# One hybrid transformer layer: two feed-forward blocks around two attention kinds

A Trainium2 kernel in raw Bass, and a series of changes to it. Each change is traced through the code, then its result is given.

The kernel keeps a 1024-wide residual for 576 tokens in `res` and runs a gated feed-forward block, value and rotary query/key projections, two kinds of attention, an output projection, a second feed-forward block and a final norm. The sync engine streams weight blocks into four `raw` slots; Activation and Vector split each block into `w_hi` and `w_lo`, and the tensor engine sums three products per block in the banks of `acc`. Activation also computes the exponentials, square roots and high parts, Vector the maxima, low parts and evacuations, and GpSimd the sums of squares and the rotary adds. The attention part follows a static list `EVENTS` that the tensor, Activation and Vector engines walk. Order between engines, and between most dependent instructions of one engine, comes from counting semaphores such as `block_used`, `split_ready`, `rope_done`, `scores_done` and `ssq_added`.

## The inputs

The reference program's inputs, by name, type and shape:

~~~text
x_prompt: float32 [1, 512, 1024]
x_sample: float32 [1, 64, 1024]
cache_a_k: float32 [1, 1, 128, 2, 64]
cache_a_v: float32 [1, 1, 128, 2, 64]
cache_b_k: float32 [1, 1, 512, 8, 64]
cache_b_v: float32 [1, 1, 512, 4, 128]
ffn1_norm: float32 [1, 1024]
ffn1_w_gate: float32 [1, 1024, 2816]
ffn1_w_up: float32 [1, 1024, 2816]
ffn1_w_down: float32 [1, 2816, 1024]
mix_norm: float32 [1, 1024]
w_in: float32 [1, 1024, 2304]
attn_sinks: float32 [1, 8]
lambda_q1: float32 [1, 64]
lambda_k1: float32 [1, 64]
lambda_q2: float32 [1, 64]
lambda_k2: float32 [1, 64]
subln_norm: float32 [1, 128]
w_out: float32 [1, 1024, 1024]
ffn2_norm: float32 [1, 1024]
ffn2_w_gate: float32 [1, 1024, 2816]
ffn2_w_up: float32 [1, 1024, 2816]
ffn2_w_down: float32 [1, 2816, 1024]
final_norm: float32 [1024]
~~~

## The kernel

This version passes the check below. Parts that the changes do not touch are left out, as marked.

~~~python
import concourse.bass as bass
import numpy as np
from concourse import mybir
from contextlib import ExitStack
FP32 = mybir.dt.float32
FP32R = mybir.dt.float32r
ALU = mybir.AluOpType
ACT = mybir.ActivationFunctionType
AX = mybir.AxisListType
P = 128
D_MODEL, D_FF = 1024, 2816
SEQ, DEC = 512, 64
TOK = SEQ + DEC
HALF = TOK // 2
CHUNK, HEAD = 64, 64
PAST, A_PAST = 512, 128
KD = D_MODEL // P
KF = D_FF // P
KF_HALF = KF // 2
PAIRS = 4
B_HEADS = 4
SEQ_TILES = SEQ // P
TOK_TILES = SEQ_TILES + 1
V_COLS = 640
V_HALF = V_COLS // 2
V_K = KD // 2
SLOT = KF_HALF * P
RAW_SLOTS, SPLIT_SLOTS = 4, 2
EPS = 1e-6
NEG = -1e30
SCALE = HEAD ** -0.5
LAM_INIT = 0.2
BANK = 512
TILES = ["ka", "qa0", "qa1", "qa2", "qa3"] + [f"{n}b{h}" for h in range(B_HEADS) for n in "kq"]
V_BLOCKS = 4
FFN_BLOCKS = 2 * KF + 2 * KD
W_V = FFN_BLOCKS
W_TILES = W_V + V_BLOCKS
W_OUT = W_TILES + len(TILES)
W_FFN2 = W_OUT + KD
BLOCKS = W_FFN2 + FFN_BLOCKS
def block_width(w):
    if W_V <= w < W_TILES:
        return V_K * V_HALF
    for first in (0, W_FFN2):
        if first + 2 * KF <= w < first + FFN_BLOCKS:
            return KF_HALF * P
    return KD * P
# ... lines 49 to 55 left out
    def fill(n):
        for _ in range(n):
            if done[0] < len(TILES) * KD:
                events.append(("k", done[0] // KD, done[0] % KD))
                done[0] += 1
    def need(n):
        kind, t, _ = units[n]
        last = TILES.index(f"qa{t}" if kind[0] == "A" else f"qb{t}")
        while done[0] < (last + 1) * KD:
            fill(1)
# ... lines 66 to 91 left out
UNITS, ROUNDS, EVENTS = make_schedule()
def hybrid_step(nc, a, o):
    stack = ExitStack()
    with stack:
        def sb(name, shape, dt=FP32, where=stack):
            return where.enter_context(nc.sbuf_tensor(name, shape, dt))
        def sem(name):
            return stack.enter_context(nc.semaphore(name))
# ... lines 100 to 117 left out
            def am(name, shape, dt=FP32):
                return sb(name, shape, dt, att_mem)
# ... lines 120 to 151 left out
        acc = stack.enter_context(nc.psum_tensor("acc", [P, 8, BANK], FP32))
        NORM_BANK = 4
# ... lines 154 to 208 left out
        def norms_u(phase):
            return KD * phase
        T_BANK, O_BANK = 6, 7
        V_BANK = [4, 5, 6, 7, 0]
        def tile_users(b):
            name = TILES[b]
            return [n for n, u in enumerate(UNITS) if u[0] != "L" and (
                name == "ka" and u[0][0] == "A" or name == f"qa{u[1]}" and u[0][0] == "A"
                or name[1] == "b" and int(name[2]) == u[1] and u[0][0] == "B")]
# ... lines 218 to 227 left out
        copy_count = {n: i + 1 for i, n in enumerate(b_order)}
        def mix_tile(n):
            return UNITS[n][1] + (PAIRS if UNITS[n][0] == "L" else 0)
        def pair(n):
            return 2 + 2 * (order_at[n] % 2)
        def wait_scores_banks(pe, n):
            if order_at[n] < 2:
                return
            former = bank_order[order_at[n] - 2]
            if UNITS[former][0] == "L":
                pe.wait_ge(mix_ready, mix_count[former])
            else:
                pe.wait_ge(exp_done, score_at[former] + 1)
        @block.sync
        def _(sp):
            def load_block(base, i, per, j, src, width, first=False):
                w = base + per * i + j
                slot = (base + j) % RAW_SLOTS
                if not first:
                    sp.wait_ge(split_ready, w - RAW_SLOTS + 1)
                sp.dma_start(raw[slot][:, 0:width], src).then_inc(raw_in[slot], 16)
            sp.dma_start(gains[:], a["gains"]).then_inc(gains_in, 16)
            sp.dma_start(res[:, 0:4, :], a["x"][:, 0:4, :]).then_inc(x_in[0], 16)
            for w in range(RAW_SLOTS):
                if w == 2:
                    sp.dma_start(res[:, 4:8, :], a["x"][:, 4:8, :]).then_inc(x_in[1], 16)
                load_block(w, 0, 0, 0, a["w1gu"][w // 2, :, w % 2, :], KD * P, first=True)
            def ffn_loads(base, gu, dn, first):
                with sp.Fori(first, KF // 2) as i:
                    for j in range(4):
                        load_block(base, i, 4, j, a[gu][2 * i + j // 2, :, j % 2, :], KD * P)
                with sp.Fori(0, KD // 2) as i:
                    for j in range(4):
                        load_block(base + 2 * KF, i, 4, j, a[dn][2 * i + j // 2, :, j % 2, :], KF_HALF * P)
            ffn_loads(0, "w1gu", "w1d", 1)
            for c in range(V_BLOCKS):
                load_block(W_V + c, 0, 0, 0, a["w_v"][c], V_K * V_HALF)
            sp.wait_ge(block_used, FFN_BLOCKS)
            sp.dma_start(ident[:], a["ident"]).then_inc(consts_in, 16)
            sp.dma_start(trig[:], a["trig"]).then_inc(consts_in, 16)
            sp.dma_start(small[:], a["small"]).then_inc(consts_in, 16)
            for b in range(len(TILES)):
# ... lines 270 to 276 left out
                if b == 3:
                    sp.wait_ge(rope_done, 1)
                    sp.wait_ge(v_out, 2 * TOK_TILES)
                    sp.dma_start(o["ak_p"], k_a[:, SEQ - A_PAST:SEQ]).then_inc(kv_stored, 16)
                    sp.wait_ge(cache_in, 64)
                    sp.dma_start(o["ak_s"], k_all_a[:, DEC:A_PAST + DEC]).then_inc(kv_stored, 16)
                    sp.dma_start(o["av_p"], v_new[:, SEQ_TILES - 1, 0:P]).then_inc(kv_stored, 16)
                    sp.dma_start(o["av_s"][0:DEC, :], v_past_a[DEC:A_PAST, :]).then_inc(kv_stored, 16)
                    sp.dma_start(o["av_s"][DEC:A_PAST, :], v_new[0:DEC, SEQ_TILES, 0:P]).then_inc(kv_stored, 16)
                    sp.dma_start(o["bv_p"], v_new[:, 0:SEQ_TILES, P:V_COLS]).then_inc(kv_stored, 16)
                    sp.dma_start(o["bv_s"], v_new[0:DEC, SEQ_TILES, P:V_COLS]).then_inc(kv_stored, 16)
                if b >= 8 and b % 2 == 0:
                    h = (b - 8) // 2
                    sp.wait_ge(rope_done, TILES.index(f"kb{h}") + 1)
                    sp.dma_start(o["bk_p"][h], k_b[:, h % 2, :]).then_inc(k_stored[h], 16)
            for i in range(KD):
                load_block(W_OUT + i, 0, 0, 0, a["w_out"][i], KD * P)
                if i == 2:
                    sp.wait_ge(rope_done, len(TILES))
                    h = B_HEADS - 1
                    sp.dma_start(o["bk_p"][h], k_b[:, h % 2, :]).then_inc(k_stored[h], 16)
                    sp.dma_start(o["bk_s"], k_all_b[:, :, PAST:PAST + DEC]).then_inc(kv_stored, 16)
            ffn_loads(W_FFN2, "w2gu", "w2d", 0)
            for d in range(KD):
                sp.wait_ge(y_ready, d + 1)
                sp.dma_start(o["y"][:, d, :], res[:, d, :]).then_inc(y_stored, 16)
            sp.wait_ge(y_stored, 16 * KD)
            sp.wait_ge(kv_stored, KV_STORES)
            for h in range(B_HEADS):
                sp.wait_ge(k_stored[h], 16)
        @block.tensor
        def _(pe):
            def block_ready(w):
                pe.wait_ge(split_ready, w + 1)
            def feature_products(bank, slot, k_in_slot, hi, lo, k, first, last):
                col = k_in_slot * P
                for n, (w_part, x_part) in enumerate(((w_hi, hi), (w_hi, lo), (w_lo, hi))):
                    for t in range(2):
                        m = nc.tensor.matmul(acc[:, bank + t, 0:HALF], w_part[slot][:, col:col + P],
                                             x_part[:, k, t * HALF:(t + 1) * HALF],
                                             start=first and n == 0, stop=last and n == 2)
                return m
            def norm_sums(norm, bank):
                pe.wait_ge(ssq_added, KD * (norm + 1))
                for t in range(2):
                    m = nc.tensor.matmul(acc[:, bank + t, 0:HALF], ones[:], ssq[:, t * HALF:(t + 1) * HALF],
                                         start=True, stop=True)
                m.then_inc(sum_done, 1)
            def gate_up(base, i, ffn, peeled):
                for j in range(2):
                    for part in range(2):
                        q = 2 * j + part
                        block_ready(base + 4 * i + q)
                        bank = 2 * q
                        if not peeled or i > 0:
                            pe.wait_ge((g_out, u_out)[part], KF * ffn + 2 * i + j - 1)
                        elif j == 1 and part == 0:
                            pe.wait_ge(rms_done, NORMS_BEFORE[ffn] + 1)
                        for k in range(KD):
                            if peeled and q == 0:
                                pe.wait_ge(u_ready, norms_u(2 * ffn) + k + 1)
                            m = feature_products(bank, (base + q) % SPLIT_SLOTS, k, u_hi, u_lo, k,
                                                 k == 0, k == KD - 1)
                        m.then_inc(block_used, 1)
                        if peeled and q == 0:
                            norm_sums(2 * ffn, NORM_BANK)
            def ffn(base, ffn_no):
                gate_up(base, 0, ffn_no, True)
                with pe.Fori(1, KF // 2) as i:
                    gate_up(base, i, ffn_no, False)
                down = base + 2 * KF
                def down_pair(i, peeled):
                    for j in range(2):
                        if not peeled:
                            pe.wait_ge(res_ready, DOWNS_BEFORE[ffn_no] + 2 * i + j - 1)
                        for c in range(2):
                            q = 2 * j + c
                            block_ready(down + 4 * i + q)
                            for kk in range(KF_HALF):
                                k = c * KF_HALF + kk
                                if peeled and j == 0:
                                    pe.wait_ge(h_ready, KF * ffn_no + k + 1)
                                m = feature_products(2 * j, (down + q) % SPLIT_SLOTS, kk, h_hi, h_lo, k,
                                                     k == 0, k == KF - 1)
                            m.then_inc(block_used, 1)
                pe.wait_ge(u_out, KF * ffn_no + KF - 1)
                down_pair(0, True)
                with pe.Fori(1, KD // 2) as i:
                    down_pair(i, False)
            pe.wait_ge(set_up, 2)
            ffn(0, 0)
            for c in range(2):
                for kc in range(2):
                    w = W_V + 2 * c + kc
                    block_ready(w)
                    for tt in range(TOK_TILES):
                        n_tok = P if tt < SEQ_TILES else DEC
                        if kc == 0:
                            if c == 1:
                                pe.wait_ge(v_out, tt + 1)
                            elif tt == TOK_TILES - 1:
                                pe.wait_ge(res_ready, KD - 1)
                        for k in range(V_K):
                            kg = V_K * kc + k
                            if c == 0 and tt == 0:
                                pe.wait_ge(u_ready, norms_u(1) + kg + 1)
                            tok = slice(tt * P, tt * P + n_tok)
                            for n, (x_part, w_part) in enumerate(((u_hi, w_hi), (u_hi, w_lo), (u_lo, w_hi))):
                                m = nc.tensor.matmul(
                                    acc[0:n_tok, V_BANK[tt], 0:V_HALF], x_part[:, kg, tok],
                                    w_part[w % SPLIT_SLOTS][:, k * V_HALF:(k + 1) * V_HALF],
                                    start=kg == 0 and n == 0, stop=kg == KD - 1 and n == 2)
                        if kc == 1 and tt < TOK_TILES - 1:
                            m.then_inc(v_done, 1)
                    m.then_inc(block_used, 1)
                    if c == 0 and kc == 0:
                        norm_sums(1, 2)
                        for tt in range(TOK_TILES):
                            n_tok = P if tt < SEQ_TILES else DEC
                            m = nc.tensor.matmul(acc[0:n_tok, 1, tt:tt + 1], ssq[:, tt * P:tt * P + n_tok],
                                                 ones[:, 0:1], start=True, stop=True)
                        m.then_inc(sum_done, 1)
            def scores(n):
                kind, t, i = UNITS[n]
                bank = pair(n)
                names = ("ka", f"qa{t}") if kind[0] == "A" else (f"kb{t}", f"qb{t}")
                pe.wait_ge(rope_done, max(TILES.index(x) for x in names) + 1)
                wait_scores_banks(pe, n)
                if n == 0:
                    pe.wait_ge(v_out, 2 * TOK_TILES)
                if kind in ("As", "Bs"):
                    pe.wait_ge(cache_in, 64)
                if kind == "A":
                    for e in range(2):
                        rows = slice(HEAD * e, HEAD * e + HEAD)
                        for qi in range(2):
                            tile = 2 * i + qi
                            first = max(tile - 1, 0)
                            m = nc.tensor.matmul(
                                acc[:, bank + e, 256 * qi + (P if tile == 0 else 0):256 * (qi + 1)],
                                q_a[rows, t % 2, tile * P:(tile + 1) * P], k_a[rows, first * P:(tile + 1) * P],
                                start=True, stop=True)
                elif kind == "As":
                    m = nc.tensor.matmul(acc[:, bank, 0:A_PAST + DEC], q_diag[:, TILES.index(f"qa{t}") % 2, :],
                                         k_all_a[:], start=True, stop=True)
                elif kind == "B":
                    for e in range(2):
                        rows = slice(HEAD * e, HEAD * e + HEAD)
                        m = nc.tensor.matmul(acc[:, bank + e, 0:(i + 1) * P], q_b[rows, t % 2, i * P:(i + 1) * P],
                                             k_b[rows, t % 2, 0:(i + 1) * P], start=True, stop=True)
                else:
                    for c in range(2):
                        m = nc.tensor.matmul(acc[:, bank + c, 0:HALF], q_diag[:, TILES.index(f"qb{t}") % 2, :],
                                             k_all_b[:, t, c * HALF:(c + 1) * HALF], start=True, stop=True)
                m.then_inc(scores_done, 1)
            def transposes(r):
                n, part = ROUNDS[r]
# ... lines 434 to 492 left out
            def heads_back(n):
                h = UNITS[n][1]
                wait_scores_banks(pe, n)
                pe.wait_ge(ob_ready, h + 1)
                bank = pair(n)
                for tt in range(SEQ_TILES):
                    nc.tensor.transpose(acc[:, bank, tt * P:(tt + 1) * P], o_b[:, h % 2, tt, :], ident[:])
                nc.tensor.transpose(acc[:, bank + 1, 0:DEC], o_b[0:DEC, h % 2, SEQ_TILES, :],
                                    ident[0:DEC, 0:DEC]).then_inc(ob_turned, 1)
            for event in EVENTS:
                if event[0] == "k":
                    _, b, k = event
                    if k == 0:
                        block_ready(W_TILES + b)
                        if b == 0:
                            pe.wait_ge(v_out, 2 * TOK_TILES)
                            pe.wait_ge(rms_done, 3)
                        else:
                            pe.wait_ge(x_out, b)
                    m = feature_products(0, (W_TILES + b) % SPLIT_SLOTS, k, u_hi, u_lo, k, k == 0, k == KD - 1)
                    if k == KD - 1:
                        m.then_inc(block_used, 1)
                elif event[0] == "S":
                    scores(event[1])
# ... lines 517 to 522 left out
            for d in range(KD):
                block_ready(W_OUT + d)
                bank = 2 * (d % 2)
                if d >= 2:
                    pe.wait_ge(res_ready, KD + d - 1)
                elif d == 0:
                    pe.wait_ge(x_out, len(TILES))
                else:
                    pe.wait_ge(exp_done, len(score_order))
                    pe.wait_ge(mix_ready, mix_count[bank_order[-1]])
                for k in range(KD):
                    if d == 0:
                        pe.wait_ge(mix_ready, max(c for n, c in mix_count.items() if mix_tile(n) == k))
                    m = feature_products(bank, (W_OUT + d) % SPLIT_SLOTS, k, mix_hi, mix_lo, k, k == 0, k == KD - 1)
                m.then_inc(block_used, 1)
            pe.wait_ge(res_ready, 2 * KD)
            ffn(W_FFN2, 1)
            norm_sums(3, NORM_BANK)
        @block.scalar
        def _(act):
            def hi_part(w, width, w_static):
                act.wait_ge(raw_in[w_static % RAW_SLOTS], 16 * arrivals(w, w_static))
                if w_static >= SPLIT_SLOTS:
                    act.wait_ge(block_used, w - SPLIT_SLOTS + 1)
                nc.scalar.activation(w_hi[w_static % SPLIT_SLOTS][:, 0:width],
                                     raw[w_static % RAW_SLOTS][:, 0:width], ACT.Copy).then_inc(hi_ready, 1)
            def arrivals(w, w_static):
                if isinstance(w, int):
                    return w // RAW_SLOTS + 1
                return w_static // RAW_SLOTS + 1 + w.iteration
            class Later:
                def __init__(self, first, i):
                    self.first, self.iteration = first, i
                def __sub__(self, n):
                    return self.first - n + 4 * self.iteration
            def square(d):
                act.wait_ge(ssq_added, square.before + d)
                nc.scalar.activation(sq[:], res[:, d, :], ACT.Square).then_inc(sq_ready, 1)
            def rms(count, bank):
                act.wait_ge(sum_done, count + 1)
                nc.scalar.activation(rrow[:, :].rearrange("p (t n) -> p t n", t=2), acc[:, bank:bank + 2, 0:HALF],
                                     ACT.Sqrt, scale=1.0 / D_MODEL, bias=eps[:, 0:1]).then_inc(rms_done, 1)
            def u_hi_part(norm, d):
                nc.scalar.activation(u_hi[:, d, :], res[:, d, :], ACT.Copy,
                                     scale=gains[:, norm, d:d + 1]).then_inc(uhi_ready, 1)
            def static_wait():
                act.wait_ge(gains_in, 16)
            act.wait_ge(gains_in, 16)
            act.wait_ge(set_up, 2)
            for d in range(KD):
                act.wait_ge(x_in[d // 4], 16)
                u_hi_part(0, d)
                if d == 0:
# ... lines 576 to 580 left out
            def gate_up(base, i, ffn_no, last=False):
                for j in range(2):
                    for part in range(2):
                        q = 2 * j + part
                        w_static = base + q + 2
                        w = Later(w_static, i) if not isinstance(i, int) else w_static + 4 * i
                        width = block_width(w) if isinstance(w, int) else KD * P
                        hi_part(w, width, w_static)
                        if part == 0:
                            if isinstance(i, int) and i == 0 and j == 0:
                                rms(NORMS_BEFORE[ffn_no], NORM_BANK)
                            act.wait_ge(g_out, KF * ffn_no + 2 * i + j + 1)
                            nc.scalar.activation(gate[:], gate[:], ACT.Silu).then_inc(silu_done, 1)
                        else:
                            act.wait_ge(h_full, KF * ffn_no + 2 * i + j + 1)
                            static_wait()
                            nc.scalar.activation(h_hi[:, 2 * i + j, :], up[:], ACT.Copy).then_inc(hhi_ready, 1)
            def residual_next(norm, d, count):
                act.wait_ge(res_ready, count + d + 1)
                act.wait_ge(ssq_added, KD * norm + d)
                static_wait()
                if norm < 3:
                    nc.scalar.activation(u_hi[:, d, :], res[:, d, :], ACT.Copy,
                                         scale=gains[:, norm, bass.ds(d, 1)]).then_inc(uhi_ready, 1)
                nc.scalar.activation(sq[:], res[:, d, :], ACT.Square).then_inc(sq_ready, 1)
            def ffn(base, ffn_no):
                gate_up(base, 0, ffn_no)
                with act.Fori(1, KF // 2 - 1) as i:
                    gate_up(base, i, ffn_no)
                gate_up(base, KF // 2 - 1, ffn_no)
                down = base + 2 * KF
                def down_pair(i):
                    for j in range(2):
                        for c in range(2):
                            w_static = down + 2 * j + c + 2
                            w = Later(w_static, i) if not isinstance(i, int) else w_static + 4 * i
                            if not isinstance(w, int) or w < BLOCKS:
                                hi_part(w, block_width(w) if isinstance(w, int) else SLOT, w_static)
                        residual_next(2 * ffn_no + 1, 2 * i + j, DOWNS_BEFORE[ffn_no])
                with act.Fori(0, KD // 2 - 1) as i:
                    down_pair(i)
                down_pair(KD // 2 - 1)
            ffn(0, 0)
            for c in range(2):
                for kc in range(2):
                    w = W_V + 2 * c + kc
                    hi_part(w + 2, block_width(w + 2), w + 2)
                    if c == 0 and kc == 0:
                        rms(1, 2)
                        act.wait_ge(sum_done, 3)
                        nc.scalar.activation(r_tok[:, 0, 0:SEQ_TILES], acc[:, 1, 0:SEQ_TILES], ACT.Sqrt,
                                             scale=1.0 / D_MODEL, bias=eps[:, 0:1])
# ... lines 633 to 695 left out
            def outputs(r):
                n, part = ROUNDS[r]
                kind, t, i = UNITS[n]
                if kind == "A" and part == 0:
                    return
                act.wait_ge(o_done, r + 1)
                if kind[0] == "A":
                    to = slice(256 * i, 256 * (i + 1)) if kind == "A" else slice(SEQ, TOK)
                    nc.scalar.activation(mix_hi[:, t, to], acc[:, O_BANK, 0:to.stop - to.start],
                                         ACT.Copy).then_inc(mixhi_ready, 1)
                else:
                    tt = SEQ_TILES if kind == "Bs" else i
                    n_tok = DEC if kind == "Bs" else P
                    if t >= 2:
                        act.wait_ge(ob_turned, t - 1)
                    nc.scalar.activation(o_b[0:n_tok, t % 2, tt, :], acc[0:n_tok, O_BANK, 0:P],
                                         ACT.Copy).then_inc(o_copied, 1)
                    m = None
            def root(n):
                h = UNITS[n][1]
                act.wait_ge(ss_ready, TOK_TILES * (h + 1))
                nc.scalar.activation(ss_o[:, 1, h % 2, 0:TOK_TILES], ss_o[:, 0, h % 2, 0:TOK_TILES], ACT.Sqrt,
                                     scale=1.0 / P, bias=eps[:, 0:1]).then_inc(ss_root, 1)
            def mix_hi_b(n):
                h = UNITS[n][1]
                act.wait_ge(ob_turned, h + 1)
                act.wait_ge(coef_ready, 1)
                bank = pair(n)
                nc.scalar.activation(mix_hi[:, PAIRS + h, 0:SEQ], acc[:, bank, :], ACT.Copy, scale=lam[:, 6:7])
                nc.scalar.activation(mix_hi[:, PAIRS + h, SEQ:TOK], acc[:, bank + 1, 0:DEC], ACT.Copy,
                                     scale=lam[:, 6:7]).then_inc(mixhi_ready, 1)
            for event in EVENTS:
                if event[0] == "k" and event[2] == KD - 1:
                    w = W_TILES + event[1]
                    hi_part(w + 2, block_width(w + 2), w + 2)
                elif event[0] == "S":
                    exps(event[1])
                elif event[0] == "T":
                    copy_turned(event[1])
# ... lines 735 to 746 left out
        def _(dve):
            chain = [0]
            def then(ins):
                chain[0] += 1
                ins.then_inc(dv, 1)
                dve.wait_ge(dv, chain[0])
            def lo_part(w, width, w_static):
                dve.wait_ge(hi_ready, w + 1)
                nc.vector.tensor_tensor(w_lo[w_static % SPLIT_SLOTS][:, 0:width], raw[w_static % RAW_SLOTS][:, 0:width],
                                        w_hi[w_static % SPLIT_SLOTS][:, 0:width].bitcast(FP32),
                                        ALU.subtract).then_inc(split_ready, 1)
            def u_lo_part(norm, d):
                nc.vector.scalar_tensor_tensor(out=u_lo[:, d, :], in0=res[:, d, :], scalar=gains[:, norm, bass.ds(d, 1)],
                                               in1=u_hi[:, d, :].bitcast(FP32), op0=ALU.mult,
                                               op1=ALU.subtract).then_inc(u_ready, 1)
            nc.vector.memset(ones[:], 1.0).then_inc(set_up, 1)
            nc.vector.memset(eps[:], EPS).then_inc(set_up, 1)
            dve.wait_ge(gains_in, 16)
# ... lines 765 to 769 left out
            def halves(t):
                return t.rearrange("p (t n) -> p t n", t=2)
            def gate_up(base, i, ffn_no):
                for j in range(2):
                    f = 2 * i + j
                    for part in range(2):
                        q = 2 * j + part
                        w = base + 4 * i + q + 2
                        lo_part(w, block_width(w) if isinstance(w, int) else KD * P, base + q + 2)
                        bank = 2 * q
                        dve.wait_ge(block_used, w - 1)
                        if part == 0:
                            if isinstance(i, int) and i == 0 and j == 0:
                                dve.wait_ge(rms_done, NORMS_BEFORE[ffn_no] + 1)
                                nc.vector.reciprocal(rrow[:], rrow[:]).then_inc(r_ready, 1)
                                dve.wait_ge(r_ready, NORMS_BEFORE[ffn_no] + 1)
                            nc.vector.tensor_tensor(halves(gate[:, :]), acc[:, bank:bank + 2, 0:HALF], halves(rrow[:, :]),
                                                    ALU.mult).then_inc(g_out, 1)
                        else:
                            nc.vector.tensor_tensor(halves(up[:, :]), acc[:, bank:bank + 2, 0:HALF], halves(rrow[:, :]),
                                                    ALU.mult).then_inc(u_out, 1)
                            dve.wait_ge(u_out, KF * ffn_no + f + 1)
                            dve.wait_ge(silu_done, KF * ffn_no + f + 1)
                            nc.vector.tensor_tensor(up[:], up[:], gate[:], ALU.mult).then_inc(h_full, 1)
                            dve.wait_ge(h_full, KF * ffn_no + f + 1)
                            dve.wait_ge(hhi_ready, KF * ffn_no + f + 1)
                            nc.vector.tensor_tensor(h_lo[:, f, :], up[:], h_hi[:, f, :].bitcast(FP32),
                                                    ALU.subtract).then_inc(h_ready, 1)
            def next_u(norm, d):
                dve.wait_ge(uhi_ready, norms_u(norm) + d + 1)
                u_lo_part(norm, d)
            def ffn(base, ffn_no):
                gate_up(base, 0, ffn_no)
                with dve.Fori(1, KF // 2 - 1) as i:
                    gate_up(base, i, ffn_no)
                gate_up(base, KF // 2 - 1, ffn_no)
                down = base + 2 * KF
                def down_pair(i):
                    for j in range(2):
                        d = 2 * i + j
                        for c in range(2):
                            w = down + 4 * i + 2 * j + c + 2
                            if not isinstance(w, int) or w < BLOCKS:
                                lo_part(w, block_width(w) if isinstance(w, int) else SLOT, down + 2 * j + c + 2)
                        dve.wait_ge(block_used, down + 4 * i + 2 * j + 2)
                        nc.vector.scalar_tensor_tensor(out=halves(res[:, d, :]), in0=acc[:, 2 * j:2 * j + 2, 0:HALF],
                                                       scalar=0.5, in1=halves(res[:, d, :]), op0=ALU.mult,
                                                       op1=ALU.add).then_inc(res_ready, 1)
                        if ffn_no == 0:
                            next_u(1, d)
                with dve.Fori(0, KD // 2 - 1) as i:
                    down_pair(i)
                down_pair(KD // 2 - 1)
# ... lines 823 to 849 left out
            def take_projection(b):
                dve.wait_ge(block_used, W_TILES + b + 1)
                if b == 0:
                    dve.wait_ge(trig_ready, 2)
                else:
                    dve.wait_ge(rope_done, b)
                nc.vector.stream_shuffle(halves(turned[:, :]), acc[:, 0:2, 0:HALF],
                                         [(i + 16) % 32 for i in range(32)]).then_inc(turn_done, 1)
                nc.vector.tensor_tensor(halves(rope_x[:, :]), acc[:, 0:2, 0:HALF], halves(trig_r[:, 0, :]),
                                        ALU.mult).then_inc(x_out, 1)
            def maxima(n):
                kind, t, i = UNITS[n]
# ... lines 862 to 864 left out
                s = st[:, par]
                dve.wait_ge(scores_done, sl + 1)
                if kind == "A":
                    v = acc[:, bank:bank + 2, :].rearrange("p b (q n) -> p (b q) n", q=2)
                    nc.vector.memset(v[0:CHUNK, :, 192:256], NEG)
                    if i == 0:
                        nc.vector.memset(acc[:, bank:bank + 2, 0:P], NEG)
                        then(nc.vector.memset(acc[CHUNK:P, bank:bank + 2, 256:256 + CHUNK], NEG))
                    else:
                        then(nc.vector.memset(v[CHUNK:P, :, 0:CHUNK], NEG))
                    then(nc.vector.reduce_max(s[:, 0, 0:4], v, AX.X))
                    cols, sink = slice(0, 4), sink_p[:, t, :]
                elif kind == "As":
                    then(nc.vector.reduce_max(s[:, 0, 0:1], acc[:, bank, 0:A_PAST + DEC], AX.X))
                    cols, sink = slice(0, 1), sink_s[:, t:t + 1]
                elif kind == "B":
# ... lines 881 to 889 left out
                else:
                    cols = slice(0, 2 if kind == "B" else 1)
                    nc.vector.tensor_scalar(s[:, 1, cols], s[:, 0, cols], -SCALE, None, ALU.mult).then_inc(max_ready, 1)
            def normalise(n):
                kind, t, i = UNITS[n]
# ... lines 895 to 897 left out
                pr = probs[:, par, :]
                dve.wait_ge(exp_done, sl + 1)
                cols = slice(0, {"A": 4, "As": 1, "B": 2, "Bs": 1}[kind])
                if kind[0] == "A":
# ... lines 902 to 921 left out
            def outputs(r):
# ... lines 923 to 926 left out
                if kind[0] == "A":
                    dve.wait_ge(mixhi_ready, mix_count[n])
                    to = slice(256 * i, 256 * (i + 1)) if kind == "A" else slice(SEQ, TOK)
                    m = nc.vector.tensor_tensor(mix_lo[:, t, to], acc[:, O_BANK, 0:to.stop - to.start],
                                                mix_hi[:, t, to].bitcast(FP32), ALU.subtract)
                    m.then_inc(mix_ready, 1)
                else:
                    tt = SEQ_TILES if kind == "Bs" else i
                    n_tok = DEC if kind == "Bs" else P
                    dve.wait_ge(o_copied, copy_count[n])
                    if copy_count[n] > 1:
                        dve.wait_ge(ss_ready, copy_count[n] - 1)
                    nc.vector.tensor_tensor_reduce(out=sq_o[0:n_tok, :], in0=o_b[0:n_tok, t % 2, tt, :],
                                                   in1=o_b[0:n_tok, t % 2, tt, :], scale=1.0, scalar=0.0,
                                                   op0=ALU.mult, op1=ALU.add,
                                                   accum_out=ss_o[0:n_tok, 0, t % 2, tt:tt + 1]).then_inc(ss_ready, 1)
            def heads_back(n):
                h = UNITS[n][1]
# ... lines 945 to 950 left out
                bank = pair(n)
                dve.wait_ge(mixhi_ready, mix_count[n])
                nc.vector.scalar_tensor_tensor(out=mix_lo[:, PAIRS + h, 0:SEQ], in0=acc[:, bank, :], scalar=lam[:, 6:7],
                                               in1=mix_hi[:, PAIRS + h, 0:SEQ].bitcast(FP32), op0=ALU.mult,
                                               op1=ALU.subtract)
                nc.vector.scalar_tensor_tensor(out=mix_lo[:, PAIRS + h, SEQ:TOK], in0=acc[:, bank + 1, 0:DEC],
                                               scalar=lam[:, 6:7], in1=mix_hi[:, PAIRS + h, SEQ:TOK].bitcast(FP32),
                                               op0=ALU.mult, op1=ALU.subtract).then_inc(mix_ready, 1)
            for event in EVENTS:
                if event[0] == "k" and event[2] == KD - 1:
# ... lines 961 to 971 left out
            for d in range(KD):
                w = W_OUT + d
                lo_part(w + 2, block_width(w + 2), w + 2)
                dve.wait_ge(block_used, w + 1)
                bank = 2 * (d % 2)
                nc.vector.tensor_tensor(halves(res[:, d, :]), acc[:, bank:bank + 2, 0:HALF], halves(res[:, d, :]),
                                        ALU.add).then_inc(res_ready, 1)
                next_u(2, d)
            dve.wait_ge(kv_stored, KV_STORES)
            for h in range(B_HEADS):
                dve.wait_ge(k_stored[h], 16)
            ffn(W_FFN2, 1)
            dve.wait_ge(rms_done, NORMS_BEFORE[1] + 2)
            nc.vector.reciprocal(rrow[:], rrow[:]).then_inc(r_ready, 1)
            dve.wait_ge(r_ready, NORMS_BEFORE[1] + 2)
            for d in range(KD):
                nc.vector.scalar_tensor_tensor(out=res[:, d, :], in0=res[:, d, :], scalar=gains[:, 3, d:d + 1],
                                               in1=rrow[:], op0=ALU.mult, op1=ALU.mult).then_inc(y_ready, 1)
        @block.gpsimd
        def _(gp):
            steps = [0]
            def then(ins):
                steps[0] += 1
                ins.then_inc(gp_step, 1)
                gp.wait_ge(gp_step, steps[0])
            def sums(norm, times, loop=False):
                if norm:
                    gp.wait_ge(sum_done, SUMS_BEFORE[norm])
                nc.gpsimd.memset(ssq[:], 0.0).then_inc(ssq_zero, 1)
                gp.wait_ge(ssq_zero, norm + 1)
                with gp.Fori(0, KD) as d:
                    gp.wait_ge(sq_ready, KD * norm + d + 1)
                    gp.wait_ge(ssq_added, KD * norm + d)
                    nc.gpsimd.tensor_tensor(ssq[:], ssq[:], sq[:], ALU.add).then_inc(ssq_added, 1)
            sums(0, KD)
            sums(1, KD)
            gp.wait_ge(block_used, FFN_BLOCKS)
            nc.gpsimd.memset(q_diag[:], 0.0).then_inc(zeroed, 1)
            gp.wait_ge(r_ready, 3)
            gp.wait_ge(consts_in, 48)
            for c in range(2):
                nc.gpsimd.tensor_tensor(trig_r[:, c, :], trig[:, c, :], rrow[:], ALU.mult).then_inc(trig_ready, 1)
            gp.wait_ge(trig_ready, 2)
            gp.wait_ge(zeroed, 1)
            for b, name in enumerate(TILES):
                gp.wait_ge(turn_done, b + 1)
                then(nc.gpsimd.tensor_tensor(turned[:], turned[:], trig_r[:, 1, :], ALU.mult))
                gp.wait_ge(x_out, b + 1)
                if name == "ka":
                    nc.gpsimd.tensor_tensor(k_a[:], rope_x[:, 0:SEQ], turned[:, 0:SEQ], ALU.add)
                    m = nc.gpsimd.tensor_tensor(k_all_a[:, A_PAST:A_PAST + DEC], rope_x[:, SEQ:TOK],
                                                turned[:, SEQ:TOK], ALU.add)
                else:
# ... lines 1025 to 1027 left out
                    if former:
                        gp.wait_ge(scores_done, max(score_at[n] for n in former) + 1)
                    if name[0] == "k":
                        if int(name[2]) >= 2:
                            gp.wait_ge(k_stored[int(name[2]) - 2], 16)
                        nc.gpsimd.tensor_tensor(k_b[:, slot, :], rope_x[:, 0:SEQ], turned[:, 0:SEQ], ALU.add)
                        m = nc.gpsimd.tensor_tensor(k_all_b[:, int(name[2]), PAST:PAST + DEC], rope_x[:, SEQ:TOK],
                                                    turned[:, SEQ:TOK], ALU.add)
                    else:
                        dst = q_a if name[1] == "a" else q_b
                        then(nc.gpsimd.tensor_tensor(dst[:, slot, :], rope_x[:, 0:SEQ], turned[:, 0:SEQ], ALU.add))
                        before = [n for c in range(b) if TILES[c][0] == "q" and c % 2 == b % 2
                                  for n in tile_users(c) if UNITS[n][0][1:] == "s"]
                        if before:
                            gp.wait_ge(scores_done, max(score_at[n] for n in before) + 1)
                        for e in range(2):
                            rows = slice(HEAD * e, HEAD * e + HEAD)
                            m = nc.gpsimd.tensor_tensor(q_diag[rows, b % 2, rows], rope_x[rows, SEQ:TOK],
                                                        turned[rows, SEQ:TOK], ALU.add)
                            if e == 0:
                                then(m)
                m.then_inc(rope_done, 1)
                gp.wait_ge(rope_done, b + 1)
            sums(2, KD)
            sums(3, KD)
KV_STORES = 16 * 8
NORMS_BEFORE = (0, 3)
SUMS_BEFORE = (0, 1, 3, 4)
DOWNS_BEFORE = (0, 2 * KD)
last_round = {u: r for r, (u, _) in enumerate(ROUNDS)}
units_bs = [n for n, u in enumerate(UNITS) if u[0] == "Bs"]
HEAD_ORDER = np.concatenate([np.arange(0, 16), np.arange(32, 48), np.arange(16, 32), np.arange(48, 64)])
def kernel(**inputs):
# ... lines 1061 to 1064 left out
    def tiled(w, cols):
        k, n = w.shape
        return w.reshape(k // P, P, n // cols, cols).transpose(2, 1, 0, 3).reshape(n // cols, P, -1)
    def gate_up(g, u):
        return np.stack([tiled(g, P), tiled(u, P)], axis=2)
    def down(w):
        t = tiled(w, P).reshape(KD, P, 2, -1)
        return t
    def per_partition(v):
        return v.reshape(-1, P).T
# ... lines 1075 to 1079 left out
    def head_cols(w, heads):
        return np.concatenate([w[:, h * HEAD + HEAD_ORDER] for h in heads], axis=1)
# ... lines 1082 to 1090 left out
    def keys(c, heads):
        c = c[:, :, HEAD_ORDER]
        return c.transpose(1, 2, 0).reshape(heads // 2, P, -1)
# ... lines 1094 to 1096 left out
    dims = np.tile(HEAD_ORDER, 2)
# ... lines 1098 to 1101 left out
    sink_s = np.concatenate([np.tile(sinks[0:4], (HEAD, 1)), np.tile(sinks[4:8], (HEAD, 1))], axis=0)
    lam = np.concatenate([x[n][0] for n in ("lambda_q1", "lambda_k1", "lambda_q2", "lambda_k2")])[None]
    small = np.concatenate([np.tile(sink_p, (P, 1)), sink_s, x["subln_norm"][0][:, None], np.tile(lam, (P, 1))], axis=1)
# ... lines 1105 to 1123 left out
    a = {k: nc.dram_tensor(f"in_{k}", v.shape, mybir.dt.from_np(v.dtype), kind="ExternalInput").ap()
         for k, v in arrays.items()}
    o = {k: nc.dram_tensor(f"out_{k}", s, FP32, kind="ExternalOutput").ap() for k, s in outs.items()}
# ... lines 1127 to 1130 left out
    def keys_back(k, heads):
        return k.reshape(heads, HEAD, -1)[:, back].transpose(2, 0, 1)
# ... lines 1133 to 1142 left out
~~~

## The check

Each version is built for the chip and then run in the instruction-level simulator with its race detector on. The run must end, and the outputs must be finite and agree with the reference within bounds. A version can fail by a data race (a PSUM bank conflict among them), a semaphore race, a deadlock, NaN or inf, wrong values, a read of memory that it has not written, or a refusal by the build. The simulator fills memory that was never written with NaN and refuses most reads of bytes that still belong to an earlier tile.

## Change 1, to the kernel above

~~~diff
--- before.py
+++ after.py
@@ -565,8 +565,6 @@
             def u_hi_part(norm, d):
                 nc.scalar.activation(u_hi[:, d, :], res[:, d, :], ACT.Copy,
                                      scale=gains[:, norm, d:d + 1]).then_inc(uhi_ready, 1)
-            def static_wait():
-                act.wait_ge(gains_in, 16)
             act.wait_ge(gains_in, 16)
             act.wait_ge(set_up, 2)
             for d in range(KD):
@@ -593,15 +591,13 @@
                             nc.scalar.activation(gate[:], gate[:], ACT.Silu).then_inc(silu_done, 1)
                         else:
                             act.wait_ge(h_full, KF * ffn_no + 2 * i + j + 1)
-                            static_wait()
                             nc.scalar.activation(h_hi[:, 2 * i + j, :], up[:], ACT.Copy).then_inc(hhi_ready, 1)
             def residual_next(norm, d, count):
                 act.wait_ge(res_ready, count + d + 1)
-                act.wait_ge(ssq_added, KD * norm + d)
-                static_wait()
                 if norm < 3:
                     nc.scalar.activation(u_hi[:, d, :], res[:, d, :], ACT.Copy,
                                          scale=gains[:, norm, bass.ds(d, 1)]).then_inc(uhi_ready, 1)
+                act.wait_ge(ssq_added, KD * norm + d)
                 nc.scalar.activation(sq[:], res[:, d, :], ACT.Square).then_inc(sq_ready, 1)
             def ffn(base, ffn_no):
                 gate_up(base, 0, ffn_no)
@@ -869,9 +865,7 @@
                     nc.vector.memset(v[0:CHUNK, :, 192:256], NEG)
                     if i == 0:
                         nc.vector.memset(acc[:, bank:bank + 2, 0:P], NEG)
-                        then(nc.vector.memset(acc[CHUNK:P, bank:bank + 2, 256:256 + CHUNK], NEG))
-                    else:
-                        then(nc.vector.memset(v[CHUNK:P, :, 0:CHUNK], NEG))
+                    then(nc.vector.memset(v[CHUNK:P, :, 0:CHUNK], NEG))
                     then(nc.vector.reduce_max(s[:, 0, 0:4], v, AX.X))
                     cols, sink = slice(0, 4), sink_p[:, t, :]
                 elif kind == "As":
@@ -934,8 +928,6 @@
                     tt = SEQ_TILES if kind == "Bs" else i
                     n_tok = DEC if kind == "Bs" else P
                     dve.wait_ge(o_copied, copy_count[n])
-                    if copy_count[n] > 1:
-                        dve.wait_ge(ss_ready, copy_count[n] - 1)
                     nc.vector.tensor_tensor_reduce(out=sq_o[0:n_tok, :], in0=o_b[0:n_tok, t % 2, tt, :],
                                                    in1=o_b[0:n_tok, t % 2, tt, :], scale=1.0, scalar=0.0,
                                                    op0=ALU.mult, op1=ALU.add,
@@ -990,10 +982,6 @@
         @block.gpsimd
         def _(gp):
             steps = [0]
-            def then(ins):
-                steps[0] += 1
-                ins.then_inc(gp_step, 1)
-                gp.wait_ge(gp_step, steps[0])
             def sums(norm, times, loop=False):
                 if norm:
                     gp.wait_ge(sum_done, SUMS_BEFORE[norm])
@@ -1015,7 +1003,8 @@
             gp.wait_ge(zeroed, 1)
             for b, name in enumerate(TILES):
                 gp.wait_ge(turn_done, b + 1)
-                then(nc.gpsimd.tensor_tensor(turned[:], turned[:], trig_r[:, 1, :], ALU.mult))
+                nc.gpsimd.tensor_tensor(turned[:], turned[:], trig_r[:, 1, :], ALU.mult).then_inc(gp_step, 1)
+                gp.wait_ge(gp_step, b + 1)
                 gp.wait_ge(x_out, b + 1)
                 if name == "ka":
                     nc.gpsimd.tensor_tensor(k_a[:], rope_x[:, 0:SEQ], turned[:, 0:SEQ], ALU.add)
@@ -1035,7 +1024,7 @@
                                                     turned[:, SEQ:TOK], ALU.add)
                     else:
                         dst = q_a if name[1] == "a" else q_b
-                        then(nc.gpsimd.tensor_tensor(dst[:, slot, :], rope_x[:, 0:SEQ], turned[:, 0:SEQ], ALU.add))
+                        nc.gpsimd.tensor_tensor(dst[:, slot, :], rope_x[:, 0:SEQ], turned[:, 0:SEQ], ALU.add)
                         before = [n for c in range(b) if TILES[c][0] == "q" and c % 2 == b % 2
                                   for n in tile_users(c) if UNITS[n][0][1:] == "s"]
                         if before:
@@ -1044,10 +1033,7 @@
                             rows = slice(HEAD * e, HEAD * e + HEAD)
                             m = nc.gpsimd.tensor_tensor(q_diag[rows, b % 2, rows], rope_x[rows, SEQ:TOK],
                                                         turned[rows, SEQ:TOK], ALU.add)
-                            if e == 0:
-                                then(m)
                 m.then_inc(rope_done, 1)
-                gp.wait_ge(rope_done, b + 1)
             sums(2, KD)
             sums(3, KD)
 KV_STORES = 16 * 8
~~~

The change drops several waits on the Activation, Vector and GpSimd engines, moves the `ssq_added` wait in `residual_next` below the `u_hi` write, and uses one `memset` form for every `i` in `maxima`. Two things are to be checked: whether the unseparated `memset` writes that share columns of `acc` at `i == 0` are ordered, and whether `rope_done` still covers every earlier write to `q_a`, `q_b` and `q_diag`.

`v` splits each bank into columns 0:256 and 256:512, so `v[CHUNK:P, :, 0:CHUNK]` writes rows 64:128 of columns 0:64, which the bare memset of `acc[:, bank:bank + 2, 0:P]` also writes. No wait parts them, which is a fault. It runs behind `scores_done`, though, and `scores` for any A unit needs `rope_done` of at least 2, so tile `qa0` comes first. The unwaited writes of `sq_o`, behind `o_copied`, are later still.

For `qa0` GpSimd issues the `q_a` add on 128 partitions, then the `q_diag` adds on rows 0:64 and 64:128. Each Q7 core works in order and completion needs all eight, so `rope_done` covers the three writes.

Cores are counted from an instruction's first partition. Core 4 reads `rope_x` and `turned` on partitions 64 to 79 for the `q_a` add; core 0 reads them for the `e == 1` add. The last GpSimd completion wait, `gp.wait_ge(gp_step, b + 1)`, precedes both adds. Two cores may use the same partitions at once, which can corrupt data.

Verdict: it fails with a data race.

Result: the version failed with a data race.

~~~text
RaceCondition: Serialization hazard (Pool instruction with Q7 core 4 reading SBUF partitions 64-79 then Pool instruction with Q7 core 0 reading SBUF partitions 64-79): the earlier instruction is Pool instruction #38 and engine Pool is only synchronized with Pool instructions through #37 when the current instruction issues; two Q7 cores both reading, or both writing, the same 16 SBUF partitions at the same time can corrupt data and hang the Pool engine (seen on trn2 hardware). Make the Pool engine wait for the earlier instruction's completion before it issues the current one.
Earlier instruction:
I-6443 :  PL TensorTensor wait:S[x_out]>=2 out=[dt.float32@q_a_set:[[1024, 128], [1, 512]]] in=[dt.float32@rope_x_set:[[576, 128], [1, 512]], dt.float32@turned_set:[[576, 128], [1, 512]]] op=AluOpType.add 
Current instruction:
[cut]
~~~

## Change 2, to the kernel above

~~~diff
--- before.py
+++ after.py
@@ -1035,7 +1035,7 @@
                                                     turned[:, SEQ:TOK], ALU.add)
                     else:
                         dst = q_a if name[1] == "a" else q_b
-                        then(nc.gpsimd.tensor_tensor(dst[:, slot, :], rope_x[:, 0:SEQ], turned[:, 0:SEQ], ALU.add))
+                        nc.gpsimd.tensor_tensor(dst[:, slot, :], rope_x[:, 0:SEQ], turned[:, 0:SEQ], ALU.add)
                         before = [n for c in range(b) if TILES[c][0] == "q" and c % 2 == b % 2
                                   for n in tile_users(c) if UNITS[n][0][1:] == "s"]
                         if before:
~~~

The change issues the GpSimd add that writes `dst[:, slot, :]` without its `gp_step` increment and the wait on that increment. Two things are to be checked: whether the later `rope_done` increment guarantees that the `q_a` or `q_b` write has landed before `scores` reads it, and whether the remaining `gp_step` waits match the increments that `then` still counts.

For a q tile GpSimd issues the `dst` add on 128 partitions, the `q_diag` add on rows 0:64 under `then(m)`, and the `q_diag` add on rows 64:128, which raises `rope_done`. By the Trainium skill's "GPSIMD Engine Reference", a Q7 core starts an instruction when its share of the one before is finished, and an instruction completes when all eight cores have, its data landed. Completion of the `e == 0` add therefore includes the `dst` add. Both start at partition 0, so the same core serves the same partitions in each. The `e == 1` add, starting at partition 64, issues only after the `gp_step` wait. `rope_done` follows all three writes, and `scores` waits for the tile's index plus one.

`TILES` has 13 names, 8 of them q tiles. `then` is called once per tile for `turned` and once per q tile for `e == 0`, 13 + 8 = 21 calls. Each call adds one to `steps[0]`, attaches one increment and waits for that number, so every wait equals the increments issued up to it.

Verdict: it passes the check.

Result: the version passed the check.

## Change 3, to the kernel above

~~~diff
--- before.py
+++ after.py
@@ -252,8 +252,11 @@
                 if w == 2:
                     sp.dma_start(res[:, 4:8, :], a["x"][:, 4:8, :]).then_inc(x_in[1], 16)
                 load_block(w, 0, 0, 0, a["w1gu"][w // 2, :, w % 2, :], KD * P, first=True)
-            def ffn_loads(base, gu, dn, first):
-                with sp.Fori(first, KF // 2) as i:
+            def ffn_loads(base, gu, dn, skip):
+                for i in range(skip, 1):
+                    for j in range(4):
+                        load_block(base, i, 4, j, a[gu][2 * i + j // 2, :, j % 2, :], KD * P)
+                with sp.Fori(1, KF // 2) as i:
                     for j in range(4):
                         load_block(base, i, 4, j, a[gu][2 * i + j // 2, :, j % 2, :], KD * P)
                 with sp.Fori(0, KD // 2) as i:
@@ -288,13 +291,13 @@
                 if b >= 8 and b % 2 == 0:
                     h = (b - 8) // 2
                     sp.wait_ge(rope_done, TILES.index(f"kb{h}") + 1)
-                    sp.dma_start(o["bk_p"][h], k_b[:, h % 2, :]).then_inc(k_stored[h], 16)
+                    sp.dma_start(o["bk_p"][h], k_b[:, h % 2, :]).then_inc(kv_stored, 16)
             for i in range(KD):
                 load_block(W_OUT + i, 0, 0, 0, a["w_out"][i], KD * P)
                 if i == 2:
                     sp.wait_ge(rope_done, len(TILES))
-                    h = B_HEADS - 1
-                    sp.dma_start(o["bk_p"][h], k_b[:, h % 2, :]).then_inc(k_stored[h], 16)
+                    for h in (B_HEADS - 1,):
+                        sp.dma_start(o["bk_p"][h], k_b[:, h % 2, :]).then_inc(kv_stored, 16)
                     sp.dma_start(o["bk_s"], k_all_b[:, :, PAST:PAST + DEC]).then_inc(kv_stored, 16)
             ffn_loads(W_FFN2, "w2gu", "w2d", 0)
             for d in range(KD):
@@ -302,8 +305,6 @@
                 sp.dma_start(o["y"][:, d, :], res[:, d, :]).then_inc(y_stored, 16)
             sp.wait_ge(y_stored, 16 * KD)
             sp.wait_ge(kv_stored, KV_STORES)
-            for h in range(B_HEADS):
-                sp.wait_ge(k_stored[h], 16)
         @block.tensor
         def _(pe):
             def block_ready(w):
@@ -386,9 +387,10 @@
                                     acc[0:n_tok, V_BANK[tt], 0:V_HALF], x_part[:, kg, tok],
                                     w_part[w % SPLIT_SLOTS][:, k * V_HALF:(k + 1) * V_HALF],
                                     start=kg == 0 and n == 0, stop=kg == KD - 1 and n == 2)
-                        if kc == 1 and tt < TOK_TILES - 1:
-                            m.then_inc(v_done, 1)
-                    m.then_inc(block_used, 1)
+                        if kc == 1:
+                            m.then_inc(scores_done, 1)
+                    nc.tensor.matmul(acc[:, 1, BANK - 2:BANK - 1], ones[:], ones[:, 0:1],
+                                     start=True, stop=True).then_inc(block_used, 1)
                     if c == 0 and kc == 0:
                         norm_sums(1, 2)
                         for tt in range(TOK_TILES):
@@ -398,6 +400,7 @@
                         m.then_inc(sum_done, 1)
             def scores(n):
                 kind, t, i = UNITS[n]
+                at = order_at[n]
                 bank = pair(n)
                 names = ("ka", f"qa{t}") if kind[0] == "A" else (f"kb{t}", f"qb{t}")
                 pe.wait_ge(rope_done, max(TILES.index(x) for x in names) + 1)
~~~

The change peels one iteration in `ffn_loads`, moves the `bk_p` stores from `k_stored` to `kv_stored`, replaces `v_done` increments by `scores_done`, and adds a small matmul that carries `block_used`. Two things are to be checked: whether every remaining wait on `k_stored` and `v_done` has increments that satisfy it, and whether the `scores_done` and `kv_stored` thresholds still stand for the events their waiters need.

GpSimd still waits on `k_stored[int(name[2]) - 2]` for `kb2` and `kb3`, and Vector on all four `k_stored[h]`, while both `bk_p` store lines now raise `kv_stored`: a fault that would stop `kb2`. `v_done` loses its increment too. The V loop adds 2 × 5 = 10 to `scores_done`, so `sl + 1` no longer stands for a score unit, and twelve stores bring `kv_stored` to 192 against `KV_STORES` = 128.

None of these holds the tensor engine in the first two V blocks. After `kc == 0` it writes token sums to `acc[0:n_tok, 1, tt:tt + 1]` and raises `sum_done` to 3; Activation then reads bank 1 into `r_tok`. For `kc == 1` the tensor engine waits only for `block_ready(W_V + 1)` and `u_ready`, whose Activation parts were issued in `down_pair`, before those reads.

The block ends with the small matmul into `acc[:, 1, BANK - 2:BANK - 1]`, bank 1 on all partitions. It is unordered with the `r_tok` reads, a collision by the Trainium skill's "PSUM — Partial Sum Buffer".

Verdict: it fails with a data race.

Result: the version failed with a data race.

~~~text
PsumBankConflict: PSUM bank conflict (core 0): PE WRITE(acc) and the earlier Activation READ(acc) both use PSUM bank 1, partitions 0-31, and nothing orders them: the earlier instruction is Activation instruction #143 and engine PE is only synchronized with Activation instructions through #139. Two engines may not access one 2048-byte PSUM bank within the same 32-partition quadrant at the same time, reads included and whether or not their bytes overlap (here partitions 0-63 on Activation and 0-127 on PE): the bank is one single-ported RAM per partition and the hardware does not arbitrate. On trn2 the NEFF runs to completion and NRT reports TRAINIUM_NC_ERROR_TYPE_PSUM_COLLISION (NRT_EXEC_COMPLETED_WITH_ERR, code 1004), a colliding read can return corrupted data and a colliding Activation or DVE write is mostly dropped; measured for every pairing of a PE write, an Activation read or write and a DVE read or write in one block, clean across quadrants and across banks. Order the two with a semaphore wait, or put them on different banks. (neuron-cc's scheduler fences such pairs, in a pass concourse does not run; Tile serializes the accesses to each PSUM bank.)
[cut]
~~~

## Change 4, to the kernel above

~~~diff
--- before.py
+++ after.py
@@ -1044,10 +1044,7 @@
                             rows = slice(HEAD * e, HEAD * e + HEAD)
                             m = nc.gpsimd.tensor_tensor(q_diag[rows, b % 2, rows], rope_x[rows, SEQ:TOK],
                                                         turned[rows, SEQ:TOK], ALU.add)
-                            if e == 0:
-                                then(m)
                 m.then_inc(rope_done, 1)
-                gp.wait_ge(rope_done, b + 1)
             sums(2, KD)
             sums(3, KD)
 KV_STORES = 16 * 8
~~~

The change removes the GpSimd wait between the two `q_diag` half writes and the wait on `rope_done` at the end of each tile. Two things are to be checked: whether the `rope_done` increment on the second half guarantees that the first half has also landed, and whether the next tile's update of `turned` stays ordered after this tile's reads of it.

The `dst` add keeps its `then`, so both `q_diag` adds issue after it has completed. Cores are counted from an instruction's first partition, so cores 0 to 3 serve partitions 0 to 63 in the first add and 64 to 127 in the second. Each core works in order, so `rope_done` on the second covers the first.

The next tile's product over `turned` waits for `turn_done`, which `take_projection(b)` raises only after `dve.wait_ge(rope_done, b)`. Vector thus carries the former tile's completion back to GpSimd, and that update is ordered.

Tile 12, `qb3`, has no next tile. Its second `q_diag` add is followed by `sums(2, KD)`, whose wait on `sum_done` asks for 3, a count already reached in the V blocks. The `memset` of `ssq` spans 128 partitions. Core 4, which had no share of the 64-row add, can start at once on partitions 64 to 79, while core 0 still writes `q_diag` there. Two Q7 cores writing the same sixteen partitions with no wait between is a race.

Verdict: it fails with a data race.

Result: the version failed with a data race.

~~~text
RaceCondition: Serialization hazard (Pool instruction with Q7 core 0 writing SBUF partitions 64-79 then Pool instruction with Q7 core 4 writing SBUF partitions 64-79): the earlier instruction is Pool instruction #80 and engine Pool is only synchronized with Pool instructions through #78 when the current instruction issues; two Q7 cores both reading, or both writing, the same 16 SBUF partitions at the same time can corrupt data and hang the Pool engine (seen on trn2 hardware). Make the Pool engine wait for the earlier instruction's completion before it issues the current one.
Earlier instruction:
I-6587 :  PL TensorTensor out=[dt.float32@q_diag_set+16448:[[256, 64], [1, 64]]] in=[dt.float32@rope_x_set+37376:[[576, 64], [1, 64]], dt.float32@turned_set+37376:[[576, 64], [1, 64]]] op=AluOpType.add  update:S[rope_done]++1
Current instruction:
[cut]
~~~

## Change 5, to the kernel above

~~~diff
--- before.py
+++ after.py
@@ -869,9 +869,7 @@
                     nc.vector.memset(v[0:CHUNK, :, 192:256], NEG)
                     if i == 0:
                         nc.vector.memset(acc[:, bank:bank + 2, 0:P], NEG)
-                        then(nc.vector.memset(acc[CHUNK:P, bank:bank + 2, 256:256 + CHUNK], NEG))
-                    else:
-                        then(nc.vector.memset(v[CHUNK:P, :, 0:CHUNK], NEG))
+                    then(nc.vector.memset(v[CHUNK:P, :, 0:CHUNK], NEG))
                     then(nc.vector.reduce_max(s[:, 0, 0:4], v, AX.X))
                     cols, sink = slice(0, 4), sink_p[:, t, :]
                 elif kind == "As":
~~~

The change replaces the separate `i == 0` mask of `acc[CHUNK:P, bank:bank + 2, 256:256 + CHUNK]` by the `v[CHUNK:P, :, 0:CHUNK]` mask used for other `i`. Two things are to be checked: whether the elements set to `NEG` at `i == 0` are exactly those that must be masked, and whether the `memset` writes that share columns `0:CHUNK` of `acc` are ordered.

`v` views two banks as four groups of 256 columns, so `v[CHUNK:P, :, 0:CHUNK]` is rows 64:128 of columns 0:64 and 256:320 in each bank. At `i == 0` tile 0 has no former tile, and the memset of `acc[:, bank:bank + 2, 0:P]` covers columns 0:128 on all rows. The replaced mask covered rows 64:128 of columns 256:320. The extra columns 0:64 are already set to `NEG`, so the masked set is unchanged.

The memset of `0:P` carries no increment, and the next one follows it directly. `then` waits after its own instruction, so it orders `reduce_max` and not the two memsets. Both write rows 64:128 of columns 0:64 in both banks. The Trainium skill's "VectorE: DVE Perf Modes" says that the drain between Vector instructions is not a data-visibility fence, so nothing the check accepts orders these writes to `acc`.

Both store `NEG`, so a chip would end with the same bytes; the race detector still rejects the unordered overlap.

Verdict: it fails with a data race.

Result: the version failed with a data race.

~~~text
RaceCondition: Single-core race (core 0)
WRITE(acc) without proper synchronization with prior op WRITE(acc) which is DVE instruction #205, but this WRITE is only synchronized with DVE instructions through #202.
Prior Instruction I-5538 : DVE Memset out=[dt.float32@acc_set+1024:[[4096, 128], [512, 2], [1, 128]]] mode=Const constant=4048155338 
Current Instruction I-5539 : DVE Memset out=[dt.float32@acc_set+263168:[[4096, 64], [256, 4], [1, 64]]] mode=Const constant=4048155338  update:S[dv]++1
~~~

## Change 6, to the kernel above

~~~diff
--- before.py
+++ after.py
@@ -602,6 +602,7 @@
                 if norm < 3:
                     nc.scalar.activation(u_hi[:, d, :], res[:, d, :], ACT.Copy,
                                          scale=gains[:, norm, bass.ds(d, 1)]).then_inc(uhi_ready, 1)
+                act.wait_ge(ssq_added, KD * norm + d)
                 nc.scalar.activation(sq[:], res[:, d, :], ACT.Square).then_inc(sq_ready, 1)
             def ffn(base, ffn_no):
                 gate_up(base, 0, ffn_no)
@@ -869,9 +870,7 @@
                     nc.vector.memset(v[0:CHUNK, :, 192:256], NEG)
                     if i == 0:
                         nc.vector.memset(acc[:, bank:bank + 2, 0:P], NEG)
-                        then(nc.vector.memset(acc[CHUNK:P, bank:bank + 2, 256:256 + CHUNK], NEG))
-                    else:
-                        then(nc.vector.memset(v[CHUNK:P, :, 0:CHUNK], NEG))
+                    then(nc.vector.memset(v[CHUNK:P, :, 0:CHUNK], NEG))
                     then(nc.vector.reduce_max(s[:, 0, 0:4], v, AX.X))
                     cols, sink = slice(0, 4), sink_p[:, t, :]
                 elif kind == "As":
~~~

The change adds a second `ssq_added` wait before the `Square` in `residual_next`, and uses the `v[CHUNK:P, :, 0:CHUNK]` mask for every `i` in `maxima`. Two things are to be checked: whether the added wait's value is always reached without depending on the `Square` behind it, and whether the `memset` writes that share elements of `acc` at `i == 0` are ordered.

GpSimd's add number `KD * norm + d + 1` waits for `sq_ready` of `KD * norm + d + 1`, so a wait for `ssq_added` of `KD * norm + d` needs no Square beyond those issued before this one. For `norm` 1 and `d` 0 that is 8, the eight Squares of the first norm. The same wait already stands above the `u_hi` write, so the added one finds its value reached and cannot block.

In `maxima` at `i == 0` the bare memset of `acc[:, bank:bank + 2, 0:P]` writes columns 0:128 on all 128 rows of two banks. The next Vector instruction, `v[CHUNK:P, :, 0:CHUNK]`, writes rows 64:128 of columns 0:64 and 256:320. They share 64 rows by 64 columns in each bank. The first carries no semaphore, and `then` waits only behind the second. Vector's drain spaces starts and is no visibility fence, so the shared writes to `acc` are unordered and form a data race.

Both store `NEG`, so a chip would hold the same values in either order; the detector still rejects the pair.

Verdict: it fails with a data race.

Result: the version failed with a data race.

~~~text
RaceCondition: Single-core race (core 0)
WRITE(acc) without proper synchronization with prior op WRITE(acc) which is DVE instruction #205, but this WRITE is only synchronized with DVE instructions through #202.
Prior Instruction I-5554 : DVE Memset out=[dt.float32@acc_set+1024:[[4096, 128], [512, 2], [1, 128]]] mode=Const constant=4048155338 
Current Instruction I-5555 : DVE Memset out=[dt.float32@acc_set+263168:[[4096, 64], [256, 4], [1, 64]]] mode=Const constant=4048155338  update:S[dv]++1
~~~
